# A change to a kernel

A Trainium2 kernel in raw Bass for eight cores. Each change is traced through the code before it is run; then its result is given, and at the end why.

## The inputs

From the reference program:

~~~python
D_MODEL = 1024
BATCH = 8
SEQ = 2048
DEPTH = 2
DEC_BATCH = 128
DEC_SEQ = 8
PAST_LEN = 16384
N_META = 16
D_CONV = D_MODEL
CONV_W = 31
D_POOL = D_MODEL
POOL_WINDOWS = (2, 4, 8, 16)
N_POOL_GROUPS = len(POOL_WINDOWS)
POOL_GC = D_POOL // N_POOL_GROUPS
POOL_MAX = max(POOL_WINDOWS)
D_FF = ((8 * D_MODEL // 3 + 127) // 128) * 128
FFN_CONV_W = 3
D_IN = 2 * D_CONV + D_POOL + 2 * D_MODEL
EPS = 1e-6
def setup_inputs(seed: int = 0) -> dict:
    key = jax.random.key(seed)
    ks = jax.random.split(key, 24)
    f32 = jnp.float32
    nrm = lambda k, shape, s: (jax.random.normal(k, shape, f32) * s)
    return {
        "x_prompt": nrm(ks[0], (BATCH, SEQ, D_MODEL), 1.0),
        "x_sample": nrm(ks[1], (DEC_BATCH, DEC_SEQ, D_MODEL), 1.0),
        "state_conv": nrm(ks[2], (DEPTH, DEC_BATCH, CONV_W - 1, D_CONV), 0.5),
        "state_pool": nrm(ks[3], (DEPTH, DEC_BATCH, POOL_MAX - 1, D_POOL), 1.0),
        "state_ffn": nrm(ks[4], (DEPTH, DEC_BATCH, FFN_CONV_W - 1, 2 * D_FF), 1.0),
        "meta_tokens": nrm(ks[5], (N_META, D_MODEL), 1.0),
        "norm1_g": 1.0 + nrm(ks[6], (DEPTH, D_MODEL), 0.02),
        "w_in": nrm(ks[7], (DEPTH, D_MODEL, D_IN), D_MODEL ** -0.5),
        "conv_dw": nrm(ks[8], (DEPTH, CONV_W, D_CONV), CONV_W ** -0.5),
        "conv_b": nrm(ks[9], (DEPTH, D_CONV), 0.02),
        "ln_g": 1.0 + nrm(ks[10], (DEPTH, D_CONV), 0.02),
        "ln_b": nrm(ks[11], (DEPTH, D_CONV), 0.02),
        "w_conv_out": nrm(ks[12], (DEPTH, D_CONV, D_MODEL), D_CONV ** -0.5),
        "w_pool": nrm(ks[13], (DEPTH, N_POOL_GROUPS, POOL_GC, POOL_GC), POOL_GC ** -0.5),
        "pool_scale": 1.0 + nrm(ks[14], (DEPTH, D_POOL), 0.02),
        "w_out": nrm(ks[15], (DEPTH, D_MODEL, D_MODEL), D_MODEL ** -0.5),
        "norm2_g": 1.0 + nrm(ks[16], (DEPTH, D_MODEL), 0.02),
        "w_up": nrm(ks[17], (DEPTH, D_MODEL, 2 * D_FF), D_MODEL ** -0.5),
        "ffn_dw": nrm(ks[18], (DEPTH, FFN_CONV_W, 2 * D_FF), FFN_CONV_W ** -0.5),
        "w_down": nrm(ks[19], (DEPTH, D_FF, D_MODEL), D_FF ** -0.5),
        "final_g": 1.0 + nrm(ks[20], (D_MODEL,), 0.02),
    }
~~~

## The kernel

This version passes the check below. Parts that the changes do not touch are left out, as marked.

~~~python
import numpy as np
from contextlib import ExitStack
import concourse.bass as bass
import concourse.mybir as mybir
from concourse.bass_utils import run_bass_kernel_spmd
F32 = mybir.dt.float32
BF16 = mybir.dt.bfloat16
AF = mybir.ActivationFunctionType
ALU = mybir.AluOpType
D = 1024
NCH = 8
SEQ = 2048
NMETA = 16
NSEQ = 16
DSEQ = 8
NS = NSEQ * DSEQ
NTOK = NMETA + SEQ + NS
DEPTH = 2
DFF = 2816
NF = 22
CW = 31
CJ = 8
PWIN = (2, 4, 8, 16)
EPS = 1e-6
NSLOT = 6
NRING = 6
TW = 510
MAXT = 1172
V_N1G, V_CB, V_LNG, V_LNB, V_PS, V_N2G, V_FG = 0, 2, 4, 6, 8, 10, 12
NVEC = 13
class Seg:
    def __init__(self, kind, lo, n, pc):
        self.kind, self.lo, self.n, self.pc = kind, lo, n, pc
class Tile:
    def __init__(self, idx, lo, n, segs):
        self.idx, self.lo, self.n, self.segs = idx, lo, n, segs
class Group:
    def __init__(self, idx, p0, pw, has_s):
        self.idx, self.p0, self.pw, self.has_s = idx, p0, pw, has_s
        self.first, self.last = idx == 0, has_s
        self.tg = pw + (NS if has_s else 0)
        self.tiles = [Tile(i, TW * i, TW, [Seg("P", TW * i, TW, 0)]) for i in range(pw // TW)]
        lo = TW * (pw // TW)
        segs = [Seg("P", lo, pw - lo, 0)] if lo < pw else []
        if has_s:
            segs.append(Seg("S", 0, NS, pw - lo))
        if segs:
            self.tiles.append(Tile(len(self.tiles), lo, pw - lo + (NS if has_s else 0), segs))
        self.nt = len(self.tiles)
        self.end = self.nt - 1
GROUPS = [Group(0, 0, 1020, False), Group(1, 1020, 1044, True)]
NPW = 3
NWIN = NPW + NSEQ
class Sig:
    def __init__(self, handle, name, old, step=1):
        self.sem, self.name, self.step = handle, name, step
        self.at = old.at if old else {}
        self.known, self.count = bool(old), 0
    def hit(self, key):
        self.count += self.step
        self.at[key] = self.count
        return self.sem
class Engine:
    def __init__(self, eng):
        self.e, self.seen = eng, {}
    def wait_ge(self, sig, key):
        v = sig.at[key] if sig.known else sig.at.get(key, 0)
        if v > self.seen.get(sig.name, 0):
            self.e.wait_ge(sig.sem, v)
            self.seen[sig.name] = v
SIGS = ("const zsq za zg cv zp pc wp gb wco ga wo ls uv ug dn "
        "sq sd sga cs zx pb sgb sgc lsq lm2 lsd lz av ag gl "
        "rs hn fha sha glu fhz shz lvar lna lu lu2 cso et pbf pm gat xo mask dcv vt1 vt gt1 gt hw hh am xd yf gam").split()
class P:
    def __init__(self, old=None):
# ... lines 76 to 78 left out
        di = lambda name, shape: nc.dram_tensor(name, shape, F32, kind="ExternalInput").ap()
        do = lambda name, shape: nc.dram_tensor(name, shape, F32, kind="ExternalOutput").ap()
        a = self.ap = {}
        a["tokens"] = di("tokens", [128, NCH * NTOK])
        a["old_conv"] = di("old_conv", [DEPTH, NSEQ, 22, D])
        a["old_pool"] = di("old_pool", [DEPTH, NSEQ, 7, D])
        a["state_conv"] = di("state_conv", [DEPTH, 128, NCH * NSEQ * 30])
        a["state_pool"] = di("state_pool", [DEPTH, 128, NCH * NSEQ * 15])
        a["state_ffn"] = di("state_ffn", [DEPTH, 128, 2 * NF * 2 * NSEQ])
        a["vectors"] = di("vectors", [128, NCH * NVEC])
        a["conv_dw"] = di("conv_dw", [DEPTH, 128, NCH * CJ * 4])
# ... lines 90 to 99 left out
        a["nfp"] = do("nfp", [DEPTH, 128, 2 * NF * 2])
        a["ncs_old"] = do("ncs_old", [DEPTH, NSEQ, 22, D])
        a["nps_old"] = do("nps_old", [DEPTH, NSEQ, 7, D])
        a["ncs"] = do("ncs", [DEPTH, 128, NCH * NS])
        a["nps"] = do("nps", [DEPTH, 128, NCH * NS])
        a["nfs"] = do("nfs", [DEPTH, 128, 2 * NF * 2 * NSEQ])
        sb = lambda name, shape, dt=BF16: es.enter_context(nc.sbuf_tensor(name, shape, dt))
        self.bank = [es.enter_context(nc.psum_tensor(f"bank{i}", [128, 512], F32)) for i in range(8)]
        self.wslot = [sb(f"wslot{i}", [128, 8, 256]) for i in range(NSLOT)]
        self.ident = sb("ident", [128, 128], F32)
        self.identb = sb("identb", [128, 128])
# ... lines 111 to 120 left out
        self.histz = [sb(f"histz{l}", [128, NCH, 15]) for l in range(DEPTH)]
        self.sffn = sb("sffn", [128, 2 * NF, 2 * NSEQ])
        self.x = sb("x", [128, NCH, MAXT], F32)
        self.hx = sb("h", [128, NCH, 2 + MAXT])
# ... lines 125 to 128 left out
        self.f = [sb(f"f{i}", [128, 512], F32) for i in range(4)]
        self.awid = awid = 30 + 1044 + NSEQ * 38
        with ExitStack() as one:
            self.cs = one.enter_context(nc.sbuf_tensor("cs", [128, NCH, MAXT], BF16))
            with ExitStack() as four:
                self.shift = [four.enter_context(nc.sbuf_tensor("shift0", [128, 4, self.awid], BF16))]
            self.pm = one.enter_context(nc.sbuf_tensor("pm", [128, NCH, MAXT], BF16))
            self.sconv = one.enter_context(nc.sbuf_tensor("sconv", [128, NCH, NSEQ * 30], BF16))
            self.spool = one.enter_context(nc.sbuf_tensor("spool", [128, NCH, NSEQ * 15], BF16))
        self.act = sb("act", [128, NF, MAXT])
        zwid = 15 + 1044 + NSEQ * 23
        with ExitStack() as two:
            sbt = lambda name, shape, dt=BF16: two.enter_context(nc.sbuf_tensor(name, shape, dt))
            self.acc = [sbt(f"acc{i}", [128, 512], F32) for i in range(4)]
            self.gl = [sbt(f"gl{i}", [128, 512], F32) for i in range(3)]
            self.accg = [sbt(f"accg{i}", [128, 512], F32) for i in range(4)]
        self.zext = [sb(f"zext{i}", [128, zwid]) for i in range(2)]
        self.pbuf = sb("pbuf", [128, 2, MAXT])
        self.sg = [sb(f"sg{i}", [128, 512], F32) for i in range(3)]
        with ExitStack() as five:
            self.shift.append(five.enter_context(nc.sbuf_tensor("shift1", [128, 4, awid], BF16)))
        self.lnA = sb("lnA", [128, MAXT], F32)
        self.lnB = sb("lnB", [128, MAXT], F32)
        self.lz = [sb("lz0", [128, 512], F32)]
        self.lnrest = sb("lnrest", [128, 4 * awid - 4 * MAXT - 1024])
        with ExitStack() as six:
            self.tailF = [six.enter_context(nc.sbuf_tensor(f"tailF{i}", [128, 2 * NF, n], F32)) for i, n in enumerate((2, 2 * NSEQ))]
        self.tailA = [sb(f"tailA{i}", [128, NCH, n], F32) for i, n in enumerate((30, NS))]
        self.tailP = [sb(f"tailP{i}", [128, NCH, n], F32) for i, n in enumerate((15, NS))]
        self.et = [sb(f"et{i}", [128, 16], F32) for i in range(2)]
        with ExitStack() as three:
            self.aful = [three.enter_context(nc.sbuf_tensor(f"aext{i}", [128, 3 + awid], BF16)) for i in range(2)]
            self.dcv = [three.enter_context(nc.sbuf_tensor(f"dcv{i}", [128, CJ * 4, 32], BF16)) for i in range(2)]
        self.aext = [b[:, 3:] for b in self.aful]
        self.lsg = [sb(f"lsg{i}", [128, 512], F32) for i in range(3)]
        self.lz += [sb(f"lz{i}", [128, 512], F32) for i in (1, 2)]
        was = old.s if old else {}
        self.s = {n: Sig(es.enter_context(nc.semaphore(f"s_{n}")), n, was.get(n)) for n in SIGS}
        dma = lambda n: Sig(es.enter_context(nc.semaphore(n)), n, was.get(n), 16)
        for n in [f"wload{i}" for i in range(NSLOT)] + ["pin", "rin0", "rin1", "xin0", "xin1", "xin2", "yout0", "yout1", "yout2", "stin", "sfin", "mout", "fout", "scopy"]:
            self.s[n] = dma(n)
        self.wload = [self.s[f"wload{i}"] for i in range(NSLOT)]
        self.rin = [self.s["rin0"], self.s["rin1"]]
        self.xin = [self.s[f"xin{i}"] for i in range(3)]
        self.yout = [self.s[f"yout{i}"] for i in range(3)]
        self.pe, self.act_e, self.dve = Engine(nc.tensor), Engine(nc.scalar), Engine(nc.vector)
        self.pool, self.sp = Engine(nc.gpsimd), Engine(nc.sync)
        self.plan = weight_plan(a)
        self.wi = {tag: i for i, (tag, _, _) in enumerate(self.plan)}
        self.bk = old.bk if old else {}
def weight_plan(a):
    plan = []
    for G in GROUPS:
        for l in range(DEPTH):
            g = G.idx
            win, wup, wdn = a["w_in"][l], a["w_up"][l], a["w_down"][l]
            for q in range(4):
                plan.append((("za", g, l, q), win[q], 8))
                plan.append((("zg", g, l, q), win[4 + q], 8))
            for q in range(4):
                plan.append((("zp", g, l, q), win[8 + q], 8))
                plan.append((("wp", g, l, q), a["w_pool"][l, q], 2))
                plan.append((("gb", g, l, q), win[16 + q], 8))
            for q in range(4):
                plan.append((("wco", g, l, q), a["w_conv_out"][l, q], 8))
                plan.append((("ga", g, l, q), win[12 + q], 8))
            for q in range(4):
                plan.append((("wo", g, l, q), a["w_out"][l, q], 8))
            for q in range(11):
                plan.append((("uv", g, l, q), wup[q], 8))
                plan.append((("ug", g, l, q), wup[11 + q], 8))
            for q in range(4):
                for r in range(3):
                    n = min(8, NF - 8 * r)
                    plan.append((("dn", g, l, q, r), wdn[q][:, 2048 * r:2048 * r + 256 * n], n))
    return plan
def xcols(G, t):
    lo = NCH * (G.p0 + t.lo)
    return slice(lo, lo + NCH * t.n)
def sview(t, G, H):
    w = H + DSEQ
    return t[:, H + G.pw:H + G.pw + NSEQ * w].rearrange("p (s w) -> p s w", w=w)
def ext(t, G, H, seg, back):
    if seg.kind == "P":
        lo = H + seg.lo - back
        return t[:, lo:lo + seg.n]
    return sview(t, G, H)[:, :, H - back:H - back + DSEQ]
def cols(b, seg):
    v = b[:, seg.pc:seg.pc + seg.n]
    return v if seg.kind == "P" else v.rearrange("p (s t) -> p s t", t=DSEQ)
def tails(G, t, H):
    out = []
    for seg in t.segs if G.last else []:
        if seg.kind == "P":
            lo = max(seg.lo, G.pw - H)
            if seg.lo + seg.n > lo:
                out.append((0, seg.pc + lo - seg.lo, seg.lo + seg.n - lo, lo - (G.pw - H)))
        else:
            out.append((1, seg.pc, seg.n, 0))
    return out
def ab_hook(G, t):
    return 12 * t + 10
def sum_unit(G, u):
    t, c = divmod(u, 12)
    return (G.tiles[t], c) if 0 <= t < G.nt and c < NCH else None
def apply_hook(G, j):
    return ab_hook(G, G.end) + 2 + j
def wins(b, w, lo, hi):
    return b.rearrange("p (n k) -> p n k", k=w)[:, :, lo:hi]
def up_cols(b, t, back):
    return b[:, 2 - back:2 - back + t.n] if len(t.segs) == 1 else wins(b[:, 0:10 * NWIN], 10, 2 - back, 10 - back)
def tile_cols(b, t):
    return b[:, 0:t.n] if len(t.segs) == 1 else wins(b[:, 0:t.n], 8, 0, 8)
def pe_program(K):
    nc, pe, S, bk = K.nc, K.pe, K.s, K.bk
    freed = {}
    ring = [0]
    def take(name):
        b = ring[0] % NRING
        ring[0] += 1
        bk[name] = b
        return b
    def norm(kind, G, l):
        for t in G.tiles:
            if (kind, "bank6") in freed or "bank6" in freed:
                pe.wait_ge(*freed["bank6"])
            for c in range(NCH):
                i = (kind, G.idx, l, t.idx, c)
                pe.wait_ge(S["sq"], i)
                nc.tensor.matmul(K.bank[6][:, 0:t.n], lhsT=K.onesD[:, :], rhs=K.sq[sq_slot(K, i)][:, 0:t.n],
                                 start=(c == 0), stop=(c == NCH - 1)).then_inc(S["zsq"].hit(i), 1)
            freed["bank6"] = (S["sd"], (kind, G.idx, l, t.idx))
    def weight(*tag):
        i = K.wi[tag]
        pe.wait_ge(K.wload[i % NSLOT], i)
        return K.wslot[i % NSLOT]
    def dense(b, w, cc, src, t, sig, key, nkc=8):
        for kc in range(nkc):
            ins = nc.tensor.matmul(K.bank[b][:, 0:t.n], lhsT=w[:, kc, 128 * cc:128 * (cc + 1)], rhs=src[:, kc, t.lo:t.lo + t.n],
                                   start=(kc == 0), stop=(kc == nkc - 1))
        ins.then_inc(S[sig].hit(key), 1)
    pe.wait_ge(S["const"], "all")
    for G in GROUPS:
        g = G.idx
        for l in range(DEPTH):
            norm("n1", G, l)
            def conv(c):
                r, w = K.shift[c % 2], K.dcv[c % 2]
                pe.wait_ge(S["dcv"], (g, l, c))
                for t in G.tiles:
                    i = (g, l, c, t.idx)
                    b = take(("cv",) + i)
                    if b in freed:
                        pe.wait_ge(*freed[b])
                    pe.wait_ge(K.rin[c % 2], (g, l, c))
                    for seg in t.segs:
                        for j in range(CJ):
                            for q in range(4):
                                ins = nc.tensor.matmul(cols(K.bank[b][32 * q:32 * q + 32, :], seg), lhsT=w[:, 4 * j + q, :],
                                                       rhs=ext(r[:, q, :], G, 30, seg, 4 * j), start=(j == 0), stop=(j == CJ - 1))
                    ins.then_inc(S["cv"].hit(i), 1)
                    freed[b] = (S["cs"], i)
            for q in range(4):
                wa, wg = weight("za", g, l, q), weight("zg", g, l, q)
                for cc in range(2):
                    c = 2 * q + cc
                    for t in G.tiles:
                        i = (g, l, c, t.idx)
                        pe.wait_ge(S["hn"], ("n1", g, l, t.idx, NCH - 1))
                        b = take(("za",) + i)
                        if b in freed:
                            pe.wait_ge(*freed[b])
                        dense(b, wa, cc, K.h, t, "za", i)
                        freed[b] = (S["glu"], i)
                        b = take(("zg",) + i)
                        if b in freed:
                            pe.wait_ge(*freed[b])
                        dense(b, wg, cc, K.h, t, "zg", i)
                        freed[b] = (S["sga"], i)
                    if c > 0:
                        conv(c - 1)
            hook = [0]
            def ln_sums():
                u = hook[0] - 2
                hook[0] += 1
                if sum_unit(G, u):
                    t, c = sum_unit(G, u)
                    i = (g, l, t.idx, c)
                    if c == 0 and t.idx > 0:
                        pe.wait_ge(S["lna"], (g, l, t.idx - 1))
                    elif c == 0 and "ln" in freed:
                        pe.wait_ge(*freed["ln"])
                        pe.wait_ge(*freed["bank6"])
                    elif c == 0:
                        pe.wait_ge(*freed["bank6"])
# ... lines 324 to 327 left out
                    nc.tensor.matmul(K.bank[7][:, 0:t.n], lhsT=K.onesD[:, :], rhs=K.sq[sq_slot(K, ("ln",) + i)][:, 0:t.n],
                                     start=(c == 0), stop=(c == NCH - 1)).then_inc(S["ls"].hit(i), 1)
                    if t.idx == G.end and c == NCH - 1:
                        freed["ln"] = freed["bank6"] = (S["lna"], (g, l, t.idx))
            for q in range(4):
# ... lines 333 to 407 left out
            def up(b, w, cc, fc, t, sig, key):
                one = len(t.segs) == 1
                for kc in range(8):
                    rhs = K.hx[:, kc, t.lo:t.lo + 2 + t.n] if one else K.hw[:, kc, :]
                    ins = nc.tensor.matmul(K.bank[b][:, 0:2 + t.n if one else 10 * NWIN], lhsT=w[:, kc, 128 * cc:128 * (cc + 1)], rhs=rhs,
                                           start=(kc == 0), stop=(kc == 7 and one))
                if not one:
                    pe.wait_ge(S["sfin"], l)
                    ins = nc.tensor.matmul(wins(K.bank[b][:, 10 * NPW:10 * NWIN], 10, 0, 2), lhsT=K.identb[:, :],
                                           rhs=wins(K.sffn[:, fc, :], 2, 0, 2), start=False, stop=True)
                ins.then_inc(S[sig].hit(key), 1)
            for q in range(11):
                wv, wg = weight("uv", g, l, q), weight("ug", g, l, q)
                for cc in range(2):
                    f = 2 * q + cc
                    for t in G.tiles:
                        i = (g, l, f, t.idx)
                        if len(t.segs) == 1:
                            pe.wait_ge(S["hn"], ("n2", g, l, t.idx, NCH - 1))
                        else:
                            pe.wait_ge(S["hw"], (g, l))
                        b = take(("uv",) + i)
                        if b in freed:
                            pe.wait_ge(*freed[b])
                        up(b, wv, cc, f, t, "uv", i)
                        freed[b] = (S["vt"], i)
                        b = take(("ug",) + i)
                        if b in freed:
                            pe.wait_ge(*freed[b])
                        up(b, wg, cc, NF + f, t, "ug", i)
                        freed[b] = (S["gt"], i)
            for q in range(4):
                ws = [weight("dn", g, l, q, r) for r in range(3)]
                for cc in range(2):
                    for t in G.tiles:
                        i = (g, l, 2 * q + cc, t.idx)
                        b = take(("dn",) + i)
                        if b in freed:
                            pe.wait_ge(*freed[b])
                        pe.wait_ge(S["am"], (g, l, NF - 1, t.idx))
                        for kc in range(NF):
                            ins = nc.tensor.matmul(K.bank[b][:, 0:t.n], lhsT=ws[kc // 8][:, kc % 8, 128 * cc:128 * (cc + 1)],
                                                   rhs=K.act[:, kc, t.lo:t.lo + t.n], start=(kc == 0), stop=(kc == NF - 1))
                        ins.then_inc(S["dn"].hit(i), 1)
                        freed[b] = (S["xd"], i)
        norm("fin", G, 0)
def sq_slot(K, key):
    return K.bk.get(("sq", key), 0)
def act_program(K):
    nc, act, S, bk = K.nc, K.act_e, K.s, K.bk
    sqs, sgs, lsgs, accs, accgs, gls = [], [], [], [], [], []
    def square(key, src, n, sig):
        i = len(sqs)
        if i >= 3:
            act.wait_ge(*sqs[i - 3])
        bk[("sq", key)] = i % 3
        nc.scalar.activation(out=K.sq[i % 3][:, 0:n], in_=src, func=AF.Square).then_inc(S[sig].hit(key[1:] if sig == "lsq" else key), 1)
        sqs.append((S["ls"], key[1:]) if sig == "lsq" else (S["zsq"], key))
    def norm(kind, G, l):
        for t in G.tiles:
            for c in range(NCH):
                i = (kind, G.idx, l, t.idx, c)
                if kind == "n1" and l == 0:
                    act.wait_ge(K.xin[t.idx], G.idx)
                elif kind == "n2":
                    act.wait_ge(S["xo"], (G.idx, l, c, t.idx))
                else:
                    act.wait_ge(S["xd"], (G.idx, l - 1 if kind == "n1" else DEPTH - 1, c, t.idx))
                square(i, K.x[:, c, t.lo:t.lo + t.n], t.n, "sq")
            act.wait_ge(S["zsq"], (kind, G.idx, l, t.idx, NCH - 1))
            if sds:
                act.wait_ge(S["rs"], sds[-1])
            i = (kind, G.idx, l, t.idx)
            nc.scalar.activation(out=K.f[0][:, 0:t.n], in_=K.bank[6][:, 0:t.n], func=AF.Sqrt,
                                 bias=K.epsc[:, 0:1]).then_inc(S["sd"].hit(i), 1)
            sds.append(i)
    def sg_take():
        i = len(sgs)
        if i >= 3:
            act.wait_ge(*sgs[i - 3])
        return i % 3
    sds = []
    act.wait_ge(S["const"], "all")
    act.wait_ge(S["pin"], "all")
    for G in GROUPS:
        g = G.idx
        for l in range(DEPTH):
            norm("n1", G, l)
            def conv_out(c):
                for t in G.tiles:
                    i = (g, l, c, t.idx)
                    act.wait_ge(S["cv"], i)
                    nc.scalar.activation(out=K.cs[:, c, t.lo:t.lo + t.n], in_=K.bank[bk.get(("cv",) + i, 0)][:, 0:t.n], func=AF.Identity,
                                         bias=K.vecs[:, c, V_CB + l:V_CB + l + 1]).then_inc(S["cs"].hit(i), 1)
            for c in range(NCH):
                for t in G.tiles:
                    i = (g, l, c, t.idx)
                    act.wait_ge(S["zg"], i)
                    s = sg_take()
                    bk[("sg", "a") + i] = s
                    nc.scalar.activation(out=K.sg[s][:, 0:t.n], in_=K.bank[bk.get(("zg",) + i, 0)][:, 0:t.n],
                                         func=AF.Sigmoid).then_inc(S["sga"].hit(i), 1)
                    sgs.append((S["glu"], i))
                if c > 0:
                    conv_out(c - 1)
            hook = [0]
            def ln_work():
                u = hook[0]
                hook[0] += 1
                if sum_unit(G, u):
                    t, c = sum_unit(G, u)
                    act.wait_ge(S["cs"], (g, l, c, t.idx))
                    square(("ln", g, l, t.idx, c), K.cs[:, c, t.lo:t.lo + t.n], t.n, "lsq")
                for t in G.tiles:
                    i = (g, l, t.idx)
                    if u == ab_hook(G, t.idx):
                        act.wait_ge(S["ls"], i + (NCH - 1,))
                        if sds:
                            act.wait_ge(S["rs"], sds[-1])
                        if t.idx > 0:
                            act.wait_ge(S["lna"], (g, l, t.idx - 1))
                        nc.scalar.activation(out=K.f[0][:, 0:t.n], in_=K.bank[6][:, 0:t.n], func=AF.Square).then_inc(S["lm2"].hit(i), 1)
                        act.wait_ge(S["lvar"], i)
                        nc.scalar.activation(out=K.f[0][:, 0:t.n], in_=K.f[1][:, 0:t.n], func=AF.Sqrt,
                                             bias=K.epsc[:, 0:1]).then_inc(S["lsd"].hit(i), 1)
                j = u - apply_hook(G, 0)
                if 0 <= j < NCH * G.nt:
                    ln_apply(j)
            def ln_apply(j):
                t, c = G.tiles[j // NCH], j % NCH
                i = (g, l, t.idx, c)
                k = len(lsgs)
                if j == 0:
                    act.wait_ge(S["cv"], (g, l, NCH - 1, G.end))
                if k >= 3:
                    act.wait_ge(*lsgs[k - 3])
                bk[("ls",) + i] = k % 3
                act.wait_ge(S["lu2"], i)
                u_ = K.f[1 + j % 3]
                gc, bc = K.vecs[:, c, V_LNG + l:V_LNG + l + 1], K.vecs[:, c, V_LNB + l:V_LNB + l + 1]
                nc.scalar.activation(out=K.lsg[k % 3][:, 0:t.n], in_=u_[:, 0:t.n], func=AF.Sigmoid, scale=gc, bias=bc)
                nc.scalar.activation(out=K.lz[k % 3][:, 0:t.n], in_=u_[:, 0:t.n], func=AF.Identity, scale=gc,
                                     bias=bc).then_inc(S["lz"].hit(i), 1)
                lsgs.append((S["cso"], i))
            if G.last and l > 0:
                act.wait_ge(S["mout"], ("nps", l - 1))
                act.wait_ge(S["fout"], ("nfs", l - 1))
            for q in range(4):
                for cc in range(2):
                    for t in G.tiles:
# ... lines 558 to 562 left out
                        if q > 0:
                            act.wait_ge(S["pc"], (g, l, c - 2, G.end))
                            if not G.last:
                                act.wait_ge(S["shz"], (g, l, c - 2))
# ... lines 567 to 606 left out
            if G.last:
                act.wait_ge(S["mout"], ("nps", l))
                if l > 0:
                    act.wait_ge(S["fout"], ("nfs", l - 1))
            late = None
            def gelu(f, t):
                i = (g, l, f, t.idx)
                k = len(gls)
                if k >= 3:
                    act.wait_ge(*gls[k - 3])
                bk[("gl",) + i] = k % 3
                act.wait_ge(S["gt"], i)
                nc.scalar.activation(out=K.gl[k % 3][:, 0:t.n], in_=K.accg[bk.get(("accg",) + i, 0)][:, 0:t.n],
                                     func=AF.Gelu_apprx_tanh).then_inc(S["gl"].hit(i), 1)
                gls.append((S["am"], i))
# ... lines 622 to 644 left out
def dve_program(K):
    nc, dve, S, bk = K.nc, K.dve, K.s, K.bk
    def norm(kind, G, l, v):
        for t in G.tiles:
            i = (kind, G.idx, l, t.idx)
            dve.wait_ge(S["sd"], i)
            if hns:
                dve.wait_ge(*hns[-1])
            nc.vector.reciprocal(out=K.f[1][:, 0:t.n], in_=K.f[0][:, 0:t.n]).then_inc(S["rs"].hit(i), 1)
            dve.wait_ge(S["rs"], i)
            for c in range(NCH):
                x = K.x[:, c, t.lo:t.lo + t.n]
                sig, key = ("yf", (G.idx, t.idx, c)) if kind == "fin" else ("hn", i + (c,))
                out, rstd = x if kind == "fin" else K.h[:, c, t.lo:t.lo + t.n], K.f[1][:, 0:t.n]
                if kind == "n2" and len(t.segs) > 1:
                    out, x, rstd = wins(K.hw[:, c, :], 10, 2, 10), wins(x, 8, 0, 8), wins(rstd, 8, 0, 8)
                nc.vector.scalar_tensor_tensor(out=out, in0=x, scalar=K.vecs[:, c, v:v + 1], in1=rstd, op0=ALU.mult,
                                               op1=ALU.mult).then_inc(S[sig].hit(key), 1)
            hns.append((S[sig], key))
    def fill(G, buf, H, hist, state, sig, key):
        if G.first:
            ins = nc.vector.memset(buf[:, 0:H], 0.0)
        else:
            ins = nc.vector.tensor_copy(out=buf[:, 0:H], in_=hist)
        if G.has_s:
            ins = nc.vector.tensor_copy(out=sview(buf, G, H)[:, :, 0:H], in_=state.rearrange("p (s r) -> p s r", r=H))
        ins.then_inc(S[sig].hit(key), 1)
    hns = []
    dve.wait_ge(S["const"], "all")
    for q in range(4):
        ins = nc.vector.tensor_copy(out=K.mask[32 * q:32 * q + 32, :], in_=K.ident[32 * q:32 * q + 32, 32 * q:32 * q + 32])
    nc.vector.memset(K.hw[:], 0.0)
    nc.vector.memset(K.hx[:, :, 0:2], 0.0)
    ins.then_inc(S["mask"].hit("all"), 1)
    dve.wait_ge(S["mask"], "all")
    dve.wait_ge(S["pin"], "all")
    for G in GROUPS:
        g = G.idx
        for l in range(DEPTH):
            if l == 0:
                for t in G.tiles:
                    dve.wait_ge(K.xin[t.idx], g)
            if G.has_s:
                dve.wait_ge(S["stin"], ("p", l))
            if G.last and l > 0:
                dve.wait_ge(S["mout"], ("nps", l - 1))
                dve.wait_ge(S["fout"], ("nfs", l - 1))
            norm("n1", G, l, V_N1G + l)
            for c in range(NCH):
                ae = K.aext[c % 2]
                if c == 0 and (g, l) != (0, 0):
                    pg, pl_ = (g, l - 1) if l else (g - 1, DEPTH - 1)
                    dve.wait_ge(S["cso"], (pg, pl_, GROUPS[pg].end, NCH - 1))
                if c > 1:
                    dve.wait_ge(S["cv"], (g, l, c - 2, G.end))
                    dve.wait_ge(K.rin[c % 2], (g, l, c - 2))
                nc.vector.tensor_tensor(out=K.dcv[c % 2][:], in0=K.mask[:].unsqueeze(1).to_broadcast([128, CJ * 4, 32]),
                                        in1=K.cw[l][:, c, :].unsqueeze(2).to_broadcast([128, CJ * 4, 32]),
                                        op=ALU.mult).then_inc(S["dcv"].hit((g, l, c)), 1)
                nc.vector.memset(K.aful[c % 2][:, 0:3], 0.0)
                if g > 0:
                    dve.wait_ge(S["sha"], (g - 1, l, c))
                if c > 1 and not G.last:
                    dve.wait_ge(S["sha"], (g, l, c - 2))
                fill(G, ae, 30, K.hista[l][:, c, :], K.sconv[:, c, :], "fha", (g, l, c))
                for t in G.tiles:
                    i = (g, l, c, t.idx)
                    dve.wait_ge(S["za"], i)
                    dve.wait_ge(S["sga"], i)
                    ba, s = K.bank[bk.get(("za",) + i, 0)], K.sg[bk.get(("sg", "a") + i, 0)]
                    for kind, pl, m, tl in tails(G, t, 30):
                        nc.vector.tensor_tensor(out=K.tailA[kind][:, c, tl:tl + m], in0=ba[:, pl:pl + m], in1=s[:, pl:pl + m], op=ALU.mult)
                    for seg in t.segs:
                        ins = nc.vector.tensor_tensor(out=ext(ae, G, 30, seg, 0), in0=cols(ba, seg), in1=cols(s, seg), op=ALU.mult)
                    ins.then_inc(S["glu"].hit(i), 1)
                if not G.last:
                    dve.wait_ge(S["glu"], (g, l, c, G.end))
                    nc.vector.tensor_copy(out=K.hista[l][:, c, :], in_=ae[:, G.pw:G.pw + 30]).then_inc(S["sha"].hit((g, l, c)), 1)
            hook = [0]
            def ln_work():
                u = hook[0]
                hook[0] += 1
                for t in G.tiles:
                    i = (g, l, t.idx)
                    if u == ab_hook(G, t.idx):
                        A, B = K.lnA[:, t.lo:t.lo + t.n], K.lnB[:, t.lo:t.lo + t.n]
                        dve.wait_ge(S["lm2"], i)
                        dve.wait_ge(S["ls"], i + (NCH - 1,))
                        dve.wait_ge(*hns[-1])
                        if t.idx > 0:
                            dve.wait_ge(S["lsd"], (g, l, t.idx - 1))
                        nc.vector.tensor_tensor(out=K.f[1][:, 0:t.n], in0=K.bank[7][:, 0:t.n], in1=K.f[0][:, 0:t.n],
                                                op=ALU.subtract).then_inc(S["lvar"].hit(i), 1)
                        dve.wait_ge(S["lsd"], i)
                        nc.vector.reciprocal(out=A, in_=K.f[0][:, 0:t.n]).then_inc(S["lu"].hit(("A",) + i), 1)
                        dve.wait_ge(S["lu"], ("A",) + i)
# ... lines 741 to 743 left out
                if 0 <= j < NCH * G.nt:
# ... lines 745 to 750 left out
                    elif j == 0:
                        dve.wait_ge(S["lna"], (g, l, G.end))
                    u_ = K.f[1 + j % 3]
                    nc.vector.tensor_tensor(out=u_[:, 0:t.n], in0=K.cs[:, c, t.lo:t.lo + t.n], in1=K.lnA[:, t.lo:t.lo + t.n],
# ... lines 755 to 766 left out
            for q in range(4):
                for cc in range(2):
                    c = 2 * q + cc
                    if q > 0:
                        dve.wait_ge(S["pc"], (g, l, c - 2, G.end))
                        if not G.last:
                            dve.wait_ge(S["shz"], (g, l, c - 2))
# ... lines 774 to 780 left out
                    if not G.last:
                        dve.wait_ge(S["zx"], (g, l, c, G.end))
                        nc.vector.tensor_copy(out=K.histz[l][:, c, :], in_=K.zext[cc][:, G.pw:G.pw + 15]).then_inc(S["shz"].hit((g, l, c)), 1)
                for cc in range(2):
                    for t in G.tiles:
# ... lines 786 to 829 left out
            if G.last:
                dve.wait_ge(S["mout"], ("nps", l))
            dve.wait_ge(S["xo"], (g, l, NCH - 1, G.end))
            if not G.first:
                dve.wait_ge(S["hh"], (g - 1, l))
                nc.vector.tensor_copy(out=K.hx[:, :, 0:2], in_=K.hh[l][:])
            norm("n2", G, l, V_N2G + l)
            if not G.last:
                dve.wait_ge(S["hn"], ("n2", g, l, G.end, NCH - 1))
                nc.vector.tensor_copy(out=K.hh[l][:], in_=K.hx[:, :, G.pw:G.pw + 2]).then_inc(S["hh"].hit((g, l)), 1)
            else:
                t = G.tiles[-1]
# ... lines 842 to 846 left out
            def tap(side, name, fc, t, back, sig, key):
                a = tile_cols(K.acc[bk.get(("acc",) + key, 0)] if name == "acc" else K.accg[bk.get(("accg",) + key, 0)], t)
                nc.vector.scalar_tensor_tensor(out=a, in0=up_cols(K.bank[bk.get((side,) + key, 0)], t, back),
                                               scalar=K.fw[l][:, fc, 2 - back:3 - back], in1=a, op0=ALU.mult,
                                               op1=ALU.add).then_inc(S[sig].hit(key), 1)
# ... lines 852 to 862 left out
            for d in range(NCH):
                for t in G.tiles:
# ... lines 865 to 867 left out
                    nc.vector.tensor_tensor(out=x, in0=K.bank[bk.get(("dn",) + i, 0)][:, 0:t.n], in1=x, op=ALU.add).then_inc(S["xd"].hit(i), 1)
            dve.wait_ge(S["xd"], (g, l, NCH - 1, G.end))
        norm("fin", G, 0, V_FG)
pbfs = []
def pool_program(K):
    nc, pool, S = K.nc, K.pool, K.s
    P_ = nc.gpsimd
# ... lines 875 to 892 left out
    def load_weight(i):
        tag, src, nkc = K.plan[i]
        if i >= NSLOT:
            kind, g, l, q = K.plan[i - NSLOT][0][0:4]
            pool.wait_ge(S[kind], (g, l, 2 * q + 1, GROUPS[g].end))
        P_.dma_start(out=K.wslot[i % NSLOT][:, 0:nkc, :].rearrange("p c n -> p (c n)"),
                     in_=src[:, 0:256 * nkc]).then_inc(K.wload[i % NSLOT].hit(i), 16)
    units = [(g, l, f, t) for g in range(len(GROUPS)) for l in range(DEPTH) for f in range(NF) for t in GROUPS[g].tiles]
    place = {(g, l, f, t.idx): n for n, (g, l, f, t) in enumerate(units)}
    done = [0]
    def gate(n):
        g, l, f, t = units[n]
        i = (g, l, f, t.idx)
        pool.wait_ge(S["vt"], i)
        pool.wait_ge(S["gl"], i)
        P_.tensor_tensor(out=K.act[:, f, t.lo:t.lo + t.n], in0=K.acc[K.bk.get(("acc",) + i, 0)][:, 0:t.n],
                         in1=K.gl[K.bk.get(("gl",) + i, 0)][:, 0:t.n], op=ALU.mult).then_inc(S["am"].hit(i), 1)
    def gate_before(i):
        if i < NSLOT:
            return
        kind, g, l, q = K.plan[i - NSLOT][0][0:4]
        if kind in ("uv", "ug"):
            last = place[(g, l, 2 * q + 1, GROUPS[g].end)]
        elif kind == "dn" and q == 0:
            last = place[(g, l, NF - 1, GROUPS[g].end)] + 1
        else:
            return
        while done[0] < last:
            gate(done[0])
            done[0] += 1
    for i, (tag, _, _) in enumerate(K.plan):
        kind, g, l, q = tag[0:4]
        if i == 2:
            pool.wait_ge(K.xin[0], 0)
        if (kind, q) == ("zg", 1) and GROUPS[g].has_s:
            pg, pl_ = (g, l - 1) if l else (g - 1, DEPTH - 1)
            if pg >= 0:
                pool.wait_ge(S["dn"], (pg, pl_, NCH - 1, GROUPS[pg].end))
            P_.dma_start(out=K.sconv[:].rearrange("p c n -> p (c n)"), in_=K.ap["state_conv"][l]).then_inc(S["stin"].hit(("c", l)), 16)
            P_.dma_start(out=K.spool[:].rearrange("p c n -> p (c n)"), in_=K.ap["state_pool"][l]).then_inc(S["stin"].hit(("p", l)), 16)
            P_.dma_start(out=K.sffn[:].rearrange("p c n -> p (c n)"), in_=K.ap["state_ffn"][l]).then_inc(S["sfin"].hit(l), 16)
        gate_before(i)
        load_weight(i)
    while done[0] < len(units):
        gate(done[0])
        done[0] += 1
def sp_program(K):
    nc, sp, S, a = K.nc, K.sp, K.s, K.ap
    v3 = lambda t: t.rearrange("p c n -> p (c n)")
    def load_x(G, t):
        if G.idx > 0 and t.idx <= GROUPS[G.idx - 1].end:
            sp.wait_ge(K.yout[t.idx], G.idx - 1)
        nc.sync.dma_start(out=K.x[:, :, t.lo:t.lo + t.n], in_=a["tokens"][:, xcols(G, t)].rearrange("p (c n) -> p c n", n=t.n)
                          ).then_inc(K.xin[t.idx].hit(G.idx), 16)
    nc.sync.dma_start(out=v3(K.vecs[:]), in_=a["vectors"][:, :]).then_inc(S["pin"].hit("vecs"), 16)
    for l in range(DEPTH):
        nc.sync.dma_start(out=v3(K.cw[l][:]), in_=a["conv_dw"][l]).then_inc(S["pin"].hit(("cw", l)), 16)
        nc.sync.dma_start(out=v3(K.fw[l][:]), in_=a["ffn_dw"][l]).then_inc(S["pin"].hit("all"), 16)
    load_x(GROUPS[0], GROUPS[0].tiles[0])
    sp.wait_ge(K.wload[1], 1)
    load_x(GROUPS[0], GROUPS[0].tiles[1])
    for G in GROUPS:
        g = G.idx
        if g > 0:
            for t in G.tiles:
                load_x(G, t)
        wid = 30 + G.pw + (NSEQ * 38 if G.has_s else 0)
        for l in range(DEPTH):
            if G.first:
                sp.wait_ge(S["glu"], (g, l, 0, G.end))
                nc.sync.dma_start(out=a["ncs_old"][l], in_=a["old_conv"][l]).then_inc(S["scopy"].hit(("c", l)), 16)
                nc.sync.dma_start(out=a["nps_old"][l], in_=a["old_pool"][l]).then_inc(S["scopy"].hit(("p", l)), 16)
            for c in range(NCH):
                if c > 1:
                    sp.wait_ge(S["cv"], (g, l, c - 2, G.end))
                sp.wait_ge(S["fha"], (g, l, c))
                sp.wait_ge(S["glu"], (g, l, c, G.end))
                for q in range(4):
                    for sh in range(4):
                        nc.sync.dma_start(out=K.shift[c % 2][32 * sh:32 * sh + 32, q, 0:wid],
                                          in_=K.aful[c % 2][32 * q:32 * q + 32, 3 - sh:3 - sh + wid]).then_inc(K.rin[c % 2].hit((g, l, c)), 16)
            if G.last:
                nc.sync.dma_start(out=a["ncp"][l], in_=v3(K.tailA[0][:])).then_inc(S["mout"].hit(("ncp", l)), 16)
                nc.sync.dma_start(out=a["ncs"][l], in_=v3(K.tailA[1][:])).then_inc(S["mout"].hit(("ncs", l)), 16)
                sp.wait_ge(S["zx"], (g, l, NCH - 1, G.end))
                nc.sync.dma_start(out=a["npp"][l], in_=v3(K.tailP[0][:])).then_inc(S["mout"].hit(("npp", l)), 16)
                nc.sync.dma_start(out=a["nps"][l], in_=v3(K.tailP[1][:])).then_inc(S["mout"].hit(("nps", l)), 16)
                sp.wait_ge(S["ag"], (g, l, NF - 1, G.end))
                nc.sync.dma_start(out=a["nfp"][l], in_=v3(K.tailF[0][:])).then_inc(S["fout"].hit(("nfp", l)), 16)
                nc.sync.dma_start(out=a["nfs"][l], in_=v3(K.tailF[1][:])).then_inc(S["fout"].hit(("nfs", l)), 16)
        for t in G.tiles:
            sp.wait_ge(S["yf"], (g, t.idx, NCH - 1))
            nc.sync.dma_start(out=a["y"][:, xcols(G, t)].rearrange("p (c n) -> p c n", n=t.n), in_=K.x[:, :, t.lo:t.lo + t.n]
                              ).then_inc(K.yout[t.idx].hit(g), 16)
    sp.wait_ge(S["scopy"], ("p", DEPTH - 1))
    sp.wait_ge(S["mout"], ("nps", DEPTH - 1))
    sp.wait_ge(S["fout"], ("nfs", DEPTH - 1))
    for t in GROUPS[-1].tiles:
        sp.wait_ge(K.yout[t.idx], GROUPS[-1].idx)
def emit(old=None):
    K = P(old)
    pe_program(K)
    act_program(K)
    pbfs.clear()
    dve_program(K)
    pool_program(K)
    sp_program(K)
    K.es.close()
    return K
def build():
    return emit(emit(None)).nc
def kernel(x_prompt, x_sample, state_conv, state_pool, state_ffn, meta_tokens,
           norm1_g, w_in, conv_dw, conv_b, ln_g, ln_b, w_conv_out, w_pool, pool_scale,
           w_out, norm2_g, w_up, ffn_dw, w_down, final_g):
    n = 8
    f = lambda v: np.ascontiguousarray(np.asarray(v, dtype=np.float32))
    def chunks(v):
        v = f(v)
        lead, (r, c) = v.shape[:-2], v.shape[-2:]
        v = np.moveaxis(v.reshape(lead + (r, c // 128, 128)), -1, -3)
        return f(np.swapaxes(v, -1, -2).reshape(lead + (128, c // 128 * r)))
    def blocks(w):
        w = f(w)
        d, r, c = w.shape
        return f(w.reshape(d, r // 128, 128, c // 256, 256).transpose(0, 3, 2, 1, 4).reshape(d, c // 256, 128, r // 128 * 256))
    def unchunk(v, r):
        lead = v.shape[:-2]
        v = v.reshape(lead + (128, -1, r))
        return np.moveaxis(v, -3, -1).swapaxes(-3, -2).reshape(lead + (r, -1))
# ... lines 1022 to 1034 left out
    for b in range(n):
        m = dict(shared)
        own = slice(NSEQ * b, NSEQ * (b + 1))
        xa = np.concatenate([mt, xp[b], xs[own].reshape(NS, D)])
        m["tokens"] = np.concatenate([chunks(xa[lo:lo + k]) for lo, k in tiles], axis=1)
        m["old_conv"], m["old_pool"] = f(sc[:, own, 8:30]), f(sp[:, own, 8:15])
        m["state_conv"] = chunks(sc[:, own].reshape(DEPTH, NSEQ * 30, D))
        m["state_pool"] = chunks(sp[:, own].reshape(DEPTH, NSEQ * 15, D))
        m["state_ffn"] = chunks(sf[:, own].reshape(DEPTH, NSEQ * 2, 2 * DFF))
        in_maps.append(m)
    nc = build()
# ... lines 1046 to 1048 left out
    for b in range(n):
        ya = np.concatenate([unchunk(r[b]["y"][:, NCH * lo:NCH * (lo + k)], k) for lo, k in tiles])
        yp.append(ya[NMETA:NMETA + SEQ])
        ys.append(ya[NMETA + SEQ:].reshape(NSEQ, DSEQ, D))
        ncp.append(unchunk(r[b]["ncp"], 30))
        npp.append(unchunk(r[b]["npp"], 15))
        nfp.append(unchunk(r[b]["nfp"], 2))
        ncs.append(np.concatenate([r[b]["ncs_old"], unchunk(r[b]["ncs"], NS).reshape(DEPTH, NSEQ, DSEQ, D)], axis=2))
        nps.append(np.concatenate([r[b]["nps_old"], unchunk(r[b]["nps"], NS).reshape(DEPTH, NSEQ, DSEQ, D)], axis=2))
        nfs.append(unchunk(r[b]["nfs"], 2 * NSEQ).reshape(DEPTH, NSEQ, 2, 2 * DFF))
    return (np.stack(yp), np.concatenate(ys), np.stack(ncp, axis=1), np.stack(npp, axis=1), np.stack(nfp, axis=1),
            np.concatenate(ncs, axis=1), np.concatenate(nps, axis=1), np.concatenate(nfs, axis=1))
~~~

## The check

Each version is built for the chip and then run in the instruction-level simulator with its race detector on. The run must end, and the outputs must be finite and agree with the reference within bounds. A version can fail by a data race, a semaphore race, a deadlock, NaN or inf, wrong values, a read of memory that it has not written, or a refusal by the build. The simulator fills memory that was never written with NaN and refuses most reads of bytes that still belong to an earlier tile. The race detector takes semaphore waits and drains, with what follows from them, as order. Queue order serves between TensorE's matmuls and transposes, except in the row-tile case below; on another engine it does not order a compute instruction's write after an earlier compute instruction's read, whatever the distance. It also counts as data races, when nothing orders them, two engines on one PSUM bank and 32-partition quadrant, reads included; two matmuls from different row tiles of one tiling mode into one bank and quadrant; and two Pool instructions in which different Q7 cores both read or both write the same 16 partitions, the cores being counted from each operand's start partition. A wait on an engine's compute instruction covers its earlier compute instructions. Most reads of SBUF or PSUM bytes last written under another tensor's name are refused, padding included.

## Change 1, to the kernel above

~~~diff
--- before.py
+++ after.py
@@ -165,10 +165,11 @@
         was = old.s if old else {}
         self.s = {n: Sig(es.enter_context(nc.semaphore(f"s_{n}")), n, was.get(n)) for n in SIGS}
         dma = lambda n: Sig(es.enter_context(nc.semaphore(n)), n, was.get(n), 16)
-        for n in [f"wload{i}" for i in range(NSLOT)] + ["pin", "rin0", "rin1", "xin0", "xin1", "xin2", "yout0", "yout1", "yout2", "stin", "sfin", "mout", "fout", "scopy"]:
+        for n in [f"wload{i}" for i in range(NSLOT)] + ["pin", "rin0", "rin1", "rina0", "rina1", "xin0", "xin1", "xin2", "yout0", "yout1", "yout2", "stin", "sfin", "mout", "fout", "scopy"]:
             self.s[n] = dma(n)
         self.wload = [self.s[f"wload{i}"] for i in range(NSLOT)]
         self.rin = [self.s["rin0"], self.s["rin1"]]
+        self.rina = [self.s["rina0"], self.s["rina1"]]
         self.xin = [self.s[f"xin{i}"] for i in range(3)]
         self.yout = [self.s[f"yout{i}"] for i in range(3)]
         self.pe, self.act_e, self.dve = Engine(nc.tensor), Engine(nc.scalar), Engine(nc.vector)
@@ -281,6 +282,7 @@
                     if b in freed:
                         pe.wait_ge(*freed[b])
                     pe.wait_ge(K.rin[c % 2], (g, l, c))
+                    pe.wait_ge(K.rina[c % 2], (g, l, c))
                     for seg in t.segs:
                         for j in range(CJ):
                             for q in range(4):
@@ -453,6 +455,12 @@
         norm("fin", G, 0)
 def sq_slot(K, key):
     return K.bk.get(("sq", key), 0)
+def shifted(queue, landed, K, G, l, c, groups):
+    wid = 30 + G.pw + (NSEQ * 38 if G.has_s else 0)
+    for q in groups:
+        for sh in range(4):
+            queue.dma_start(out=K.shift[c % 2][32 * sh:32 * sh + 32, q, 0:wid],
+                            in_=K.aful[c % 2][32 * q:32 * q + 32, 3 - sh:3 - sh + wid]).then_inc(landed[c % 2].hit((G.idx, l, c)), 16)
 def act_program(K):
     nc, act, S, bk = K.nc, K.act_e, K.s, K.bk
     sqs, sgs, lsgs, accs, accgs, gls = [], [], [], [], [], []
@@ -508,6 +516,11 @@
                     nc.scalar.activation(out=K.sg[s][:, 0:t.n], in_=K.bank[bk.get(("zg",) + i, 0)][:, 0:t.n],
                                          func=AF.Sigmoid).then_inc(S["sga"].hit(i), 1)
                     sgs.append((S["glu"], i))
+                if c > 1:
+                    act.wait_ge(S["cv"], (g, l, c - 2, G.end))
+                act.wait_ge(S["fha"], (g, l, c))
+                act.wait_ge(S["glu"], (g, l, c, G.end))
+                shifted(nc.scalar, K.rina, K, G, l, c, (2, 3))
                 if c > 0:
                     conv_out(c - 1)
             hook = [0]
@@ -698,6 +711,7 @@
                 if c > 1:
                     dve.wait_ge(S["cv"], (g, l, c - 2, G.end))
                     dve.wait_ge(K.rin[c % 2], (g, l, c - 2))
+                    dve.wait_ge(K.rina[c % 2], (g, l, c - 2))
                 nc.vector.tensor_tensor(out=K.dcv[c % 2][:], in0=K.mask[:].unsqueeze(1).to_broadcast([128, CJ * 4, 32]),
                                         in1=K.cw[l][:, c, :].unsqueeze(2).to_broadcast([128, CJ * 4, 32]),
                                         op=ALU.mult).then_inc(S["dcv"].hit((g, l, c)), 1)
@@ -956,7 +970,6 @@
         if g > 0:
             for t in G.tiles:
                 load_x(G, t)
-        wid = 30 + G.pw + (NSEQ * 38 if G.has_s else 0)
         for l in range(DEPTH):
             if G.first:
                 sp.wait_ge(S["glu"], (g, l, 0, G.end))
@@ -967,10 +980,7 @@
                     sp.wait_ge(S["cv"], (g, l, c - 2, G.end))
                 sp.wait_ge(S["fha"], (g, l, c))
                 sp.wait_ge(S["glu"], (g, l, c, G.end))
-                for q in range(4):
-                    for sh in range(4):
-                        nc.sync.dma_start(out=K.shift[c % 2][32 * sh:32 * sh + 32, q, 0:wid],
-                                          in_=K.aful[c % 2][32 * q:32 * q + 32, 3 - sh:3 - sh + wid]).then_inc(K.rin[c % 2].hit((g, l, c)), 16)
+                shifted(nc.sync, K.rin, K, G, l, c, (0, 1))
             if G.last:
                 nc.sync.dma_start(out=a["ncp"][l], in_=v3(K.tailA[0][:])).then_inc(S["mout"].hit(("ncp", l)), 16)
                 nc.sync.dma_start(out=a["ncs"][l], in_=v3(K.tailA[1][:])).then_inc(S["mout"].hit(("ncs", l)), 16)
~~~

### Trace

1. The hunks in order.
 - `__init__` names: two DMA semaphores, `rina0` and `rina1`, step 16.
 - `self.rina`: a list indexed by `c % 2`.
 - PE `conv`: an added wait on `K.rina[c % 2]` at key `(g, l, c)`.
 - New module function `shifted`: 8 DMAs for two values of q, from `aful[c % 2]` to `shift[c % 2]`.
 - ACT: after the sigmoids of chunk c it waits `cv`, `fha` and `glu`, then issues q = 2, 3 on `nc.scalar`, counted on `rina`.
 - DVE: an added `rina` wait for c-2 before `dcv` and `aful` are rewritten.
 - SP: `wid` and the 16-DMA loop are replaced by `shifted` with q = 0, 1 on `rin`.

2. Names and bounds. `wid` is gone from `sp_program`, which is printed whole, and its only use was in the removed loop. `shifted` recomputes it: 30+1020 = 1050 for group 0 and 30+1044+608 = 1682 for group 1. The widest source slice is `3:3+1682`, which ends at 1685, the width of `aful`. The destination has `awid` = 1682. Operands are SBUF to SBUF, bf16 to bf16, with 32 partitions taken from dim 0. The Trainium skill's DMA page allows plain copies from SP or ACT and gives casts alone to GpSimd, so ACT is a legal issuer.

3. Coverage. Between the two callers q takes 0, 1 and 2, 3, each with sh 0..3. Every block of `shift[c % 2]` that the matmul operand `ext(r[:, q, :], ...)` reads is therefore written once per c. PE waits on both semaphores before the first matmul of each tile.

4. Semaphore values. Each c contributes 8 x 16 = 128 to `rin[c % 2]` and 128 to `rina[c % 2]`. In (g,l) = (0,0), `rina0` reaches 128 at c=0, 256 at c=2, 384 at c=4 and 512 at c=6. `hit` overwrites the key eight times, so `at[(0,0,0)]` is 128, the full count. The first `emit` uses `at.get(key, 0)`. The second has `known` true, and every key (g, l, c) was hit, because the ACT loop visits every c in every group and layer. There is no missing key. Semaphores number 60 in SIGS plus 6 plus 16, which is 82.

5. Can a `rina0` wait for 128 be met by increments of c=2? The DMAs of c=2 are issued after ACT waits `glu` of c=2, and DVE reaches that only after its own `dve.wait_ge(K.rina[c % 2], (g, l, c - 2))`. PE's wait is also earlier: `cv` of c=0 follows it. At the layer boundary, c=6 is followed by c=0 of the next layer. PE's `conv(6)` waited on 512 before the za matmuls that feed the later `glu`. Only one batch is open per semaphore, and only one queue increments each. No mixture can satisfy a wait.

6. Read after write on `aful`. Its first three columns come from a DVE memset, columns 3..32 from `fill` and the rest from the `glu` products and, in group 1, from `fill` as well. ACT waits `fha` and `glu` of `(g, l, c, G.end)`, and a wait on a DVE instruction covers DVE's earlier ones. This is the same pair that SP waits on. Order here comes from the semaphores themselves.

7. Write after read on `shift`. At c=2, ACT overwrites `shift[0]`, last read by `conv(0)`. The line `act.wait_ge(S["cv"], (g, l, c - 2, G.end))` may emit nothing, since `seen` already holds the value. The suspicion is that the order vanishes with it. At c=1, however, `conv_out(0)` waited `cv` for every tile including `G.end`, on the same engine, earlier in the stream. The DMA is issued behind that wait, so the order stands. PE's `conv(0)` had itself waited `rina0` at 128, so the writes of c=0 and c=2 are ordered too.

8. Write after read on `aful`. At c=2, DVE's `memset(K.aful[c % 2][:, 0:3])`, `fill` and products rewrite the buffer that both queues read for c=0. Both `rin` and `rina` waits precede the `dcv` write and everything after it. For c=0 and c=1 of a following layer, DVE waits `cso` of the previous layer. `cso` follows ACT's `lz`, which follows `act.wait_ge(S["cv"], (g, l, NCH - 1, G.end))`. PE's count there follows its waits for c=6 and c=7 on both semaphores.

9. Overlaid memory. `aful` and `dcv` share space with `lsg`, `lz1` and `lz2`. ACT's first write to those is behind the `cv` wait at j == 0, so ACT-queue reads of `aful` have landed. `shift0` (13456 bytes) lies under `pm` (18752 bytes). `shift1` lies under `lnA`, `lnB`, `lz0` and `lnrest`. The printed writers of `lnA` wait `ls`, which PE issues in that region. Where `conv(7)` is called is in the left-out part of `ln_sums` or after it, and is not guessed at. Any ordering through `cv` now includes `rina`, because `conv` waits both. In the opposite direction, ACT's next-layer write to `shift0` waits `glu` of c=0, which follows PE's later za matmuls. Its write to `shift1` at c=1 follows DVE's `cso` wait. SP relies on the same `glu` and `fha` waits, so ACT lacks no local wait that SP has.

10. Deadlock, group 0. ACT now stops on `glu` of c before `conv_out(c-1)`. There are two tiles, so c=0 takes ring banks 0..3. c=1 takes 4, 5, 0, 1 for za/zg, and `conv(0)` takes 2, 3. c=2 repeats that pattern, with `conv(1)` on 2, 3 needing `cs` of c=0. `glu` of c=2 needs `cv` of c=0, `rin`/`rina` of c=0, and za/zg of c=2. For their banks those matmuls need only `glu`/`sga` of c=1. `cs` of c=1, which ACT postpones, is not in that chain. At c=7 `glu` needs `cv` of c=5, whose banks need `cs` of c=4, produced by ACT at c=5. Progress holds.

11. Deadlock, group 1. Its tiles are 510, 510 and 152 columns, so each c from 1 takes 9 banks. za/zg of c occupy positions 9c-3..9c+2 and `conv(c-1)` 9c+3..9c+5. Positions 9c..9c+2 reuse the banks of `conv(c-2)`, so zg of tile 1 needs `cs` of c-2. ACT issues that in iteration c-1, now after `glu` of c-1. Does `glu` of c-1 depend on zg of c? It needs za/zg of c-1, `sga` of c-1 and `cv` of c-3. All of these come before za of c on PE. At c=2: `cs` of 0 is issued at ACT iteration 1 after `glu` of 1, whose za/zg at positions 9..11 reuses positions 3..5 of c=0, held by `sga`/`glu` of c=0. `conv(0)` needs `rina` of c=0, issued at ACT iteration 0. `conv(c-1)` reuses za t0, zg t0 and za t1 of c, freed by `glu`/`sga` of c, which do not wait on it. No cycle forms.

12. Remaining SP interplay. SP's load of x, state copies and tail stores keep their waits. DVE's wait on `rin` of c-2 needs SP to have passed `ag` of the previous layer and `yf` of the previous group, both completed upstream. ACT's `sg` slot reuse through `sgs[i - 3]` only becomes easier, since `glu` of c has been waited on.

13. Weighing. The values copied are the same bytes to the same places, so wrong values would need an ordering fault, and none was found. The riskiest new access is the ACT-queue read of `aful` against DVE's refill two chunks later, closed by `dve.wait_ge(K.rina[c % 2], (g, l, c - 2))`. The blocking `glu` wait on ACT comes next, and the bank walk closes it. The forecast is a pass.

Verdict before the run: it passes the check (chance of passing: 93 in 100).

### Result

The version passed the check. It also gave the right result on a Trainium2 chip.

## Why change 1 passed

A near version deadlocked:

~~~text
DeadlockException: Deadlock detected!
simulate(): machine quiescent with 5 timeline(s) still parked — deadlock:
  Core 0: PE waits for ACT, ACT waits for PE.
  Core 0: PE is stuck at I-149 (EventSemaphore, just before kernel.py:287): rin0 (Sem167) is 256 and must be >= 2176. ACT I-16309 (DMACopy, kernel.py:460) would add 16, but comes 10 instructions after I-16299, where ACT is stuck; 239 more instructions would add to it.
  Core 0: ACT is stuck at I-16299 (EventSemaphore, just before kernel.py:506): s_cv (Sem104) is 0 and must be >= 1. PE I-181 (Matmult, kernel.py:287) would add 1, but comes 32 instructions after I-149, where PE is stuck; 79 more instructions would add to it.
[cut]
~~~

From that version to this one:

~~~diff
--- before.py
+++ after.py
@@ -166,8 +166,9 @@
         self.s = {n: Sig(es.enter_context(nc.semaphore(f"s_{n}")), n, was.get(n)) for n in SIGS}
         dma = lambda n: Sig(es.enter_context(nc.semaphore(n)), n, was.get(n), 16)
-        for n in [f"wload{i}" for i in range(NSLOT)] + ["pin", "rin0", "rin1", "xin0", "xin1", "xin2", "yout0", "yout1", "yout2", "stin", "sfin", "mout", "fout", "scopy"]:
+        for n in [f"wload{i}" for i in range(NSLOT)] + ["pin", "rin0", "rin1", "rina0", "rina1", "xin0", "xin1", "xin2", "yout0", "yout1", "yout2", "stin", "sfin", "mout", "fout", "scopy"]:
             self.s[n] = dma(n)
         self.wload = [self.s[f"wload{i}"] for i in range(NSLOT)]
         self.rin = [self.s["rin0"], self.s["rin1"]]
+        self.rina = [self.s["rina0"], self.s["rina1"]]
         self.xin = [self.s[f"xin{i}"] for i in range(3)]
         self.yout = [self.s[f"yout{i}"] for i in range(3)]
@@ -282,4 +283,5 @@
                         pe.wait_ge(*freed[b])
                     pe.wait_ge(K.rin[c % 2], (g, l, c))
+                    pe.wait_ge(K.rina[c % 2], (g, l, c))
                     for seg in t.segs:
                         for j in range(CJ):
@@ -454,10 +456,10 @@
 def sq_slot(K, key):
     return K.bk.get(("sq", key), 0)
-def shifted(queue, K, G, l, c, groups):
+def shifted(queue, landed, K, G, l, c, groups):
     wid = 30 + G.pw + (NSEQ * 38 if G.has_s else 0)
     for q in groups:
         for sh in range(4):
             queue.dma_start(out=K.shift[c % 2][32 * sh:32 * sh + 32, q, 0:wid],
-                            in_=K.aful[c % 2][32 * q:32 * q + 32, 3 - sh:3 - sh + wid]).then_inc(K.rin[c % 2].hit((G.idx, l, c)), 16)
+                            in_=K.aful[c % 2][32 * q:32 * q + 32, 3 - sh:3 - sh + wid]).then_inc(landed[c % 2].hit((G.idx, l, c)), 16)
 def act_program(K):
     nc, act, S, bk = K.nc, K.act_e, K.s, K.bk
@@ -519,5 +521,5 @@
                 act.wait_ge(S["fha"], (g, l, c))
                 act.wait_ge(S["glu"], (g, l, c, G.end))
-                shifted(nc.scalar, K, G, l, c, (2, 3))
+                shifted(nc.scalar, K.rina, K, G, l, c, (2, 3))
                 if c > 0:
                     conv_out(c - 1)
@@ -710,4 +712,5 @@
                     dve.wait_ge(S["cv"], (g, l, c - 2, G.end))
                     dve.wait_ge(K.rin[c % 2], (g, l, c - 2))
+                    dve.wait_ge(K.rina[c % 2], (g, l, c - 2))
                 nc.vector.tensor_tensor(out=K.dcv[c % 2][:], in0=K.mask[:].unsqueeze(1).to_broadcast([128, CJ * 4, 32]),
                                         in1=K.cw[l][:, c, :].unsqueeze(2).to_broadcast([128, CJ * 4, 32]),
@@ -978,5 +981,5 @@
                 sp.wait_ge(S["fha"], (g, l, c))
                 sp.wait_ge(S["glu"], (g, l, c, G.end))
-                shifted(nc.sync, K, G, l, c, (0, 1))
+                shifted(nc.sync, K.rin, K, G, l, c, (0, 1))
             if G.last:
                 nc.sync.dma_start(out=a["ncp"][l], in_=v3(K.tailA[0][:])).then_inc(S["mout"].hit(("ncp", l)), 16)
~~~

Each `Sig` numbers its increments in the order the code emits them: `hit` adds to `count` and stores it under the key. `emit` runs `act_program` wholly before `sp_program`, so a count holds at run time only if the order of increments matches. Here `rina` is counted by ACT alone and `rin` by SP alone. The values are 128, 256, 384 and 512 for c = 0, 2, 4, 6 of the first layer, in each queue's own order, and PE and DVE wait on both.

The near version passed both queues' DMAs to `K.rin`. ACT emits first: 16 even chunks over two groups and two layers, 8 DMAs of 16 each, make 2048. SP's first eight bring key (0, 0, 0) to 2176, which overwrites ACT's value. That is the message's `must be >= 2176`, while `rin0 ... is 256`: 128 from each queue for c = 0. PE stays in front of `conv(0)`; ACT waits for `s_cv` at 1 in front of its next DMAs. The 16 landed, the one named and the 239 others make all 256. The rule comes from the code (`hit`, `emit`), and the message confirms it.

The other new stop, ACT's `glu` wait ahead of `conv_out(c - 1)`, closes too: `glu` of c needs `cs` of no chunk later than c-3 in group 0 and c-2 in group 1, and ACT issues `conv_out(c - 2)` one iteration before it waits for `glu` of c. A hang of the near version on the chip is not run.

The trace in hindsight. Steps 4 and 5 decided it: key (0,0,0) gets 128, and "only one queue increments each". The recount agrees: 82 semaphores, 13456 and 18752 bytes, widths 1050 and 1682, banks 4, 5, 0, 1 and then 2, 3 in group 0, and positions 9c-3 to 9c+5 in group 1. Step 5 gives the single queue as a guard against mixed increments; it does not spell out that emission order fixes the wait values, which is what broke the near version. Step 9 left open where `conv(7)` is called, as those lines are left out. The run met no race or deadlock there in the simulator; the correct result on the chip came from a separate run.

To carry over. When DMAs counted on one semaphore are split over two queues, check in which order the code that computes the wait values numbers them. If it numbers one engine's whole program before the other's, give each queue its own semaphore and make every consumer wait on both.
